# A change to a kernel

A Trainium2 kernel in Tile for eight cores. Each change is traced through the code before it is run; then its result is given, and at the end why.

## The inputs

From the reference program:

~~~python
D_MODEL = 1024
BATCH = 1
SEQ = 256
DEPTH = 1
N_HEADS = 8
HEAD_DIM = 64
ATTN_WIDTH = N_HEADS * HEAD_DIM
MOBA_BLOCK = 256
MOBA_TOPK = 3
Q_CHUNK = 64
NUM_BUCKETS = 32
MAX_DISTANCE = 128
POOL_WINDOWS = (2, 4, 8, 16)
POOL_GROUPS = 4
POOL_GROUP_DIM = 128
POOL_WIDTH = POOL_GROUPS * POOL_GROUP_DIM
N_BRANCHES = 2
IN_COLS = 3 * ATTN_WIDTH + POOL_WIDTH + N_BRANCHES * D_MODEL
N_EXPERTS = 32
TOP_K = 4
D_EXPERT = D_MODEL
SWIGLU_LIMIT = 7.0
SWIGLU_ALPHA = 1.702
EXPERT_BLOCK = 128
PLE_DIM = 256
RMS_EPS = 1e-6
kernel_name = "hybrid_moba_pool_moe_block"
_drawn_inputs = setup_float32
def setup_float32(seed: int = 0) -> dict:
    key = jax.random.key(0)
    ks = jax.random.split(key, 24)
    def nrm(k, shape, scale):
        return jax.random.normal(k, shape, jnp.float32) * scale
    D, E, F = D_MODEL, N_EXPERTS, D_EXPERT
    return {
        "x": nrm(ks[0], (BATCH, SEQ, D), 1.0),
        "p": nrm(ks[1], (DEPTH, BATCH, SEQ, PLE_DIM), 1.0),
        "rel_bias": nrm(ks[2], (NUM_BUCKETS, N_HEADS), 0.5),
        "norm_mix_g": 1.0 + nrm(ks[3], (DEPTH, D), 0.05),
        "w_in": nrm(ks[4], (DEPTH, D, IN_COLS), D ** -0.5),
        "pool_w": nrm(ks[5], (DEPTH, POOL_GROUPS, POOL_GROUP_DIM, POOL_GROUP_DIM), POOL_GROUP_DIM ** -0.5),
        "pool_scale": 1.0 + nrm(ks[6], (DEPTH, POOL_WIDTH), 0.1),
        "w_o_attn": nrm(ks[7], (DEPTH, ATTN_WIDTH, D), ATTN_WIDTH ** -0.5),
        "w_o_pool": nrm(ks[8], (DEPTH, POOL_WIDTH, D), POOL_WIDTH ** -0.5),
        "w_out": nrm(ks[9], (DEPTH, D, D), D ** -0.5),
        "norm_ffn_g": 1.0 + nrm(ks[10], (DEPTH, D), 0.05),
        "router_w": nrm(ks[11], (DEPTH, D, E), D ** -0.5),
        "router_b": nrm(ks[12], (DEPTH, E), 0.01),
        "w_gate_up": nrm(ks[13], (DEPTH, E, D, 2 * F), D ** -0.5),
        "b_gate_up": nrm(ks[14], (DEPTH, E, 2 * F), 0.02),
        "w_down": nrm(ks[15], (DEPTH, E, F, D), F ** -0.5),
        "b_down": nrm(ks[16], (DEPTH, E, D), 0.02),
        "norm_ple_g": 1.0 + nrm(ks[17], (DEPTH, D), 0.05),
        "w_ple_gate": nrm(ks[18], (DEPTH, D, D), D ** -0.5),
        "w_ple_proj": nrm(ks[19], (DEPTH, PLE_DIM, D), PLE_DIM ** -0.5),
        "norm_final_g": 1.0 + nrm(ks[20], (D,), 0.05),
    }
def setup_float32(seed=0):
    import zlib
    import numpy as np
    out = dict(_drawn_inputs(seed))
    spreads = {}
    factors = {'router_b': 2.729, 'b_gate_up': 6.04, 'b_down': 6.945, 'norm_ple_g': 7.255}
    for name, (base, spread) in spreads.items():
        noise = np.random.default_rng([zlib.crc32(name.encode()), seed]).standard_normal(out[name].shape)
        drawn = base * np.exp(spread * noise) if base else spread * noise
        out[name] = __import__('jax').numpy.asarray(drawn.astype(out[name].dtype))
    for name, factor in factors.items():
        out[name] = (out[name] * factor).astype(out[name].dtype)
    return out
def setup_inputs():
    return {k: jnp.asarray(v).astype(jnp.bfloat16) for k, v in setup_float32(0).items()}
~~~

## The kernel

This version passes the check below.

~~~python
import numpy as np
import concourse.bass as bass
from concourse import mybir
F32 = mybir.dt.float32
BF = mybir.dt.bfloat16
H16 = mybir.dt.float16
ALU = mybir.AluOpType
ACT = mybir.ActivationFunctionType
AX = mybir.AxisListType
AXES = ("core_a", "core_b", "hbm")
GROUPS = [list(range(8))]
EPS = 1e-6
CAP = 64
def input_shard_spec():
    return {
        "w_in": (None, None, AXES),
        "rel_bias": (None, AXES),
        "w_gate_up": (None, AXES, None, None),
        "b_gate_up": (None, AXES, None),
        "w_down": (None, AXES, None, None),
        "b_down": (None, AXES, None),
    }
def _bucket_onehot():
    n = np.arange(256)
    large = 16 + (np.log(np.maximum(n, 1).astype(np.float32) / 16) / np.log(8.0) * 16).astype(np.int32)
    bucket = np.where(n < 16, n, np.minimum(large, 31))
    oh = np.zeros((33, 512), np.float32)
    for j in range(255):
        oh[32, j] = 1.0
    for j in range(255, 511):
        oh[bucket[j - 255], j] = 1.0
    oh[32, 511] = 1.0
    return oh
def _pool_tables():
    tabs = np.zeros((8, 128, 3, 128), np.float32)
    for d in range(8):
        w = (2, 4, 8, 16)[d // 2]
        a = np.zeros((256, 256), np.float32)
        for t in range(256):
            a[t, max(0, t + 1 - w):t + 1] = 1.0 / min(t + 1, w)
            a[t, t] -= 1.0
        at = a.T
        tabs[d, :, 0] = at[0:128, 0:128]
        tabs[d, :, 1] = at[0:128, 128:256]
        tabs[d, :, 2] = at[128:256, 128:256]
    return tabs
def kernel(tc, ins, outs):
    with (
        tc.sbuf_pool(name="main", bufs=1) as sb,
        tc.sbuf_pool(name="wts", bufs=30) as wpool,
        tc.sbuf_pool(name="work", bufs=2) as work,
        tc.psum_pool(name="ps", bufs=8) as psum,
        tc.tile_pool(name="dr", bufs=1, space=bass.MemoryType.DRAM) as dram,
    ):
        with tc.manual_schedule(engines={mybir.EngineType.PE, mybir.EngineType.DVE, mybir.EngineType.Activation, mybir.EngineType.SP}):
            _body(tc, ins, outs, sb, wpool, work, psum, dram)
def _body(tc, ins, outs, sb, wpool, work, psum, dram):
    nc = tc.nc
    V, S, G, T, SP = nc.vector, nc.scalar, nc.gpsimd, nc.tensor, nc.sync
    import ml_dtypes
    bf16 = ml_dtypes.bfloat16
    id_dram = nc.inline_tensor(np.eye(128).astype(bf16), name="identity")
    oh_dram = nc.inline_tensor(_bucket_onehot().astype(bf16), name="bucket_onehot")
    pool_dram = nc.inline_tensor(_pool_tables().reshape(8 * 128, 384).astype(np.float16), name="pool_tables")
    def ps(shape, dt=F32):
        return psum.tile(shape, dt, tag="b", name="b")
    pid = nc.partition_id()
    idb = sb.tile([128, 128], BF, name="idb")
    S.dma_start(out=idb[:], in_=id_dram[:, :])
    xt = sb.tile([128, 2, 1024], BF, tag="t3", name="xt")
    xv = ins["x"][0].rearrange("(a p) c -> p a c", p=128)
    for a in range(2):
        SP.dma_start(out=xt[:, a, :], in_=xv[:, a, :])
    gv = sb.tile([28, 128], BF, name="gv")
    S.dma_start(out=gv[0:8, :], in_=ins["norm_mix_g"][0].rearrange("(k p) -> k p", p=128))
    S.dma_start(out=gv[8:16, :], in_=ins["norm_ple_g"][0].rearrange("(k p) -> k p", p=128))
    S.dma_start(out=gv[16:24, :], in_=ins["norm_ffn_g"][0].rearrange("(k p) -> k p", p=128))
    S.dma_start(out=gv[24:28, :], in_=ins["pool_scale"][0].rearrange("(k p) -> k p", p=128))
    rb = sb.tile([33, 1], BF, name="rb")
    V.memset(rb[32:33, :], -1.0e30)
    S.dma_start(out=rb[0:32, :], in_=ins["rel_bias"][:, :])
    S.preload_act_table_set("natural_log_exp_and_others")
    stream = []
    def after(i, name, reason):
        tc.add_manual_dep(i.ins, name, mybir.DependencyInfo(mybir.DependencyClass.Sync, mybir.DependencyReason.DATA), reason=reason)
    def bulk(out, in_, hold=None):
        i = SP.dma_start(out=out, in_=in_)
        if hold is not None:
            after(i, hold, "let the last exchange go first")
        if len(stream) >= 3:
            after(i, stream[-3].ins.name, "limit bulk loads in flight")
        stream.append(i)
    oh = sb.tile([33, 512], BF, name="oh")
    SP.dma_start(out=oh[:], in_=oh_dram[:, :])
    wv = ins["w_in"][0].rearrange("(k p) c -> p k c", p=128)
    win = []
    for h in range(2):
        t = wpool.tile([128, 4, 512], BF, tag="w", name="w")
        for k in range(2):
            SP.dma_start(out=t[:, 2 * k:2 * k + 2, :], in_=wv[:, 4 * h + 2 * k:4 * h + 2 * k + 2, :])
        win.append(t)
    gu_w, dn_w = {}, {}
    def gu_pieces():
        for P in range(2):
            for n in range(4):
                for kh in range(2):
                    for e in range(2):
                        t = wpool.tile([128, 4, 512], BF, tag="w", name="w")
                        src = ins["w_gate_up"][0, 2 * P + e].rearrange("(k p) f -> p k f", p=128)
                        bulk(t[:], src[:, 4 * kh:4 * kh + 4, 512 * n:512 * n + 512])
                        gu_w[P, n, e, kh] = t
                        yield
    gu_it = gu_pieces()
    def more(n=1):
        for _ in range(n):
            next(gu_it)
    ones32 = sb.tile([128, 1], F32, name="ones32")
    V.memset(ones32[:], 1.0)
    oneb = sb.tile([128, 128], BF, name="oneb")
    V.memset(oneb[:], 1.0)
    epst = sb.tile([128, 1], F32, name="epst")
    V.memset(epst[:], EPS)
    upb = sb.tile([128, 128], BF, name="upb")
    G.affine_select(out=upb[:], in_=oneb[:], pattern=[[1, 128]], compare_op=ALU.is_gt, fill=0.0, base=0, channel_multiplier=-1)
    acc = sb.tile([128, 2, 1024], BF, name="acc")
    G.memset(acc[:], 0.0)
    iota = sb.tile([128, 64], F32, name="iota")
    G.iota(iota[:], pattern=[[1, 64]], base=0, channel_multiplier=0, allow_small_or_imprecise_dtypes=True)
    id32 = sb.tile([128, 128], F32, name="id32")
    idh = sb.tile([128, 128], H16, name="idh")
    q32 = sb.tile([128, 4, 32], F32, name="q32")
    ea = sb.tile([128, 2, 32], BF, name="ea")
    sel = sb.tile([128, 8, 64], BF, name="sel")
    def rsqrt_mean(out, ssum, n):
        S.activation(out, ssum, ACT.Ln, bias=epst[0:n, :], scale=1.0 / 1024)
        S.activation(out, out, ACT.Exp, scale=-0.5)
    hankel_d = dram.tile([1, 512], BF, name="hankel_d")
    bvec = sb.tile([1, 512], BF, name="bvec")
    more()
    pt = sb.tile([128, 3, 128], H16, name="pt")
    SP.dma_start(out=pt[:].rearrange("p a b -> p (a b)"), in_=pool_dram[bass.ds(pid * 128, 128), :])
    more()
    tps = []
    for k2 in range(4):
        tp = ps([128, 2, 256], BF)
        for kk in range(2):
            for a in range(2):
                T.transpose(tp[:, kk, 128 * a:128 * a + 128], xt[:, a, 128 * (2 * k2 + kk):128 * (2 * k2 + kk) + 128], idb[:])
        tps.append(tp)
    gT = sb.tile([128, 28], F32, name="gT")
    gps = ps([128, 28], BF)
    T.transpose(gps[:], gv[:], idb[0:28, 0:28])
    V.tensor_copy(gT[:], gps[:])
    bps = ps([1, 512])
    T.matmul(bps[:], lhsT=rb[:], rhs=oh[:], start=True, stop=True)
    xT = sb.tile([128, 8, 256], H16, tag="t4", name="xT")
    for k2 in range(4):
        if k2 % 2 == 0:
            V.tensor_tensor(out=xT[:, 2 * k2:2 * k2 + 2, :], in0=tps[k2][:], in1=gT[:, 2 * k2:2 * k2 + 2].unsqueeze(2).to_broadcast([128, 2, 256]), op=ALU.mult)
        else:
            for kk in range(2):
                S.activation(xT[:, 2 * k2 + kk, :], tps[k2][:, kk, :], ACT.Copy, scale=gT[:, 2 * k2 + kk:2 * k2 + kk + 1])
    V.tensor_copy(bvec[:], bps[:])
    V.tensor_copy(idh[:], idb[:])
    V.tensor_copy(id32[:], idb[:])
    ssq = sb.tile([128, 2], F32, name="ssq")
    rst = sb.tile([128, 2], F32, name="rst")
    junk = sb.tile([128, 2, 1024], BF, tag="t1", name="junk")
    for a in range(2):
        S.activation(junk[:, a, :], xt[:, a, :], ACT.Square, accum_out=ssq[:, a:a + 1])
    rsqrt_mean(rst[:], ssq[:], 128)
    SP.dma_start(out=hankel_d[:, :], in_=bvec[:])
    more(2)
    hk = sb.tile([128, 2, 256], BF, name="hk")
    hd = hankel_d[:, :]
    SP.dma_start(out=hk[:], in_=bass.AP(hd.tensor, hd.offset, [[1, 128], [128, 2], [1, 256]]))
    more()
    woa = sb.tile([64, 8, 2, 64], BF, name="woa")
    wop = sb.tile([128, 4, 2, 64], BF, name="wop")
    for h in range(2):
        SP.dma_start(out=woa[:, :, h, :], in_=ins["w_o_attn"][0].rearrange("(k p) (h c) -> p k h c", p=64, h=2)[:, :, h, bass.ds(pid * 64, 64)])
        more()
        SP.dma_start(out=wop[:, :, h, :], in_=ins["w_o_pool"][0].rearrange("(k p) (h c) -> p k h c", p=128, h=2)[:, :, h, bass.ds(pid * 64, 64)])
        more()
    pw = sb.tile([128, 4, 2, 128], BF, name="pw")
    SP.dma_start(out=pw[64:128], in_=ins["pool_w"][0].rearrange("g (j p) d -> p g j d", p=64))
    more()
    wout = sb.tile([128, 1024], BF, name="wout")
    for h in range(2):
        SP.dma_start(out=wout[64 * h:64 * h + 64, :], in_=ins["w_out"][0, 512 * h:512 * h + 512, :][bass.ds(pid * 64, 64), :])
        more()
    xo = sb.tile([128, 256], BF, name="xo")
    pown = sb.tile([32, 256], BF, name="pown")
    pov = ins["p"][0, 0].rearrange("(a r) c -> a r c", a=2)
    for q in range(4):
        for a in range(2):
            SP.dma_start(out=xo[32 * q + 16 * a:32 * q + 16 * a + 16, :],
                         in_=ins["x"][0, 128 * a:128 * a + 128, 256 * q:256 * q + 256][bass.ds(pid * 16, 16), :])
        more()
    rw = sb.tile([128, 8, 32], BF, name="rw")
    SP.dma_start(out=rw[:], in_=ins["router_w"][0].rearrange("(k p) e -> p k e", p=128))
    gffn = sb.tile([128, 256], BF, name="gffn")
    gfin = sb.tile([128, 256], BF, name="gfin")
    gf = ins["norm_ffn_g"][0, :]
    SP.dma_start(out=gffn[:], in_=bass.AP(gf.tensor, gf.offset, [[256, 4], [0, 32], [1, 256]]))
    rbias = sb.tile([32, 32], BF, name="rbias")
    SP.dma_start(out=rbias[:], in_=ins["router_b"][0:1, :].to_broadcast([32, 32]))
    more()
    bgu = sb.tile([128, 2048], BF, name="bgu")
    G.memset(bgu[:], 0.0)
    SP.dma_start(out=bgu[0:4, :], in_=ins["b_gate_up"][0])
    SP.dma_start(out=bgu[4:8, 0:1024], in_=ins["b_down"][0])
    more()
    gf = ins["norm_final_g"][:]
    SP.dma_start(out=gfin[:], in_=bass.AP(gf.tensor, gf.offset, [[256, 4], [0, 32], [1, 256]]))
    for a in range(2):
        SP.dma_start(out=pown[16 * a:16 * a + 16, :], in_=pov[a][bass.ds(pid * 16, 16), :])
    for _ in gu_it:
        pass
    wproj = sb.tile([128, 2, 1024], BF, name="wproj")
    wpg = {}
    def load_wpg(i, hold=None):
        wpg[i] = wpool.tile([128, 2, 1024], BF, tag="w", name="w")
        bulk(wpg[i][:], ins["w_ple_gate"][0].rearrange("(k p) f -> p k f", p=128)[:, 2 * i:2 * i + 2, :], hold)
    for q in range(4):
        for P in range(2):
            for e in range(2):
                t = wpool.tile([128, 8, 256], BF, tag="w", name="w")
                src = ins["w_down"][0, 2 * P + e].rearrange("(k p) f -> p k f", p=128)
                last = (q, P, e) == (3, 1, 1)
                for ks in (slice(0, 4), slice(4, 8)) if last else (slice(0, 8),):
                    bulk(t[:, ks], src[:, ks, 256 * q:256 * q + 256])
                dn_w[q, P, e] = t
        if q == 2:
            load_wpg(0)
    load_wpg(1)
    load_wpg(2)
    pj = sb.tile([128, 2, 512], H16, tag="t5", name="pj")
    pps = [ps([128, 512]) for a in range(2)]
    for k in range(8):
        for a in range(2):
            T.matmul(pps[a][:], lhsT=xT[:, k, 128 * a:128 * a + 128], rhs=win[k // 4][:, k % 4, :], start=(k == 0), stop=(k == 7))
    S.activation(pj[:, 0, :], pps[0][:], ACT.Copy, scale=rst[:, 0:1])
    V.tensor_scalar(out=pj[:, 1, :], in0=pps[1][:], scalar1=rst[:, 1:2], scalar2=None, op0=ALU.mult)
    rc = sb.tile([128, 8, 2, 64], H16, name="rc")
    with tc.collective(replica_groups=GROUPS, shared_outs=[rc[:]], sems=1) as cc:
        (sem,) = cc.sems
        cc.remote_dma_broadcast_einops(rc[:], pj[:], remote_sem=sem, rearrange="R p a (S c) -> S p R a c")
        cc.wait_inc(sem, 16, acquire=[rc[:]])
    r32 = sb.tile([128, 32], F32, name="r32")
    V.tensor_reduce(out=r32[:], in_=idb[:].rearrange("p (r j) -> p j r", r=4), axis=AX.X, op=ALU.add)
    V.tensor_copy(q32[:], r32[:].unsqueeze(1).to_broadcast([128, 4, 32]))
    V.memset(ea[:], 0.0)
    r16 = sb.tile([128, 16], F32, name="r16")
    V.tensor_reduce(out=r16[:], in_=idb[:].rearrange("p (r j) -> p j r", r=8), axis=AX.X, op=ALU.add)
    for a in range(2):
        V.tensor_copy(ea[:, a, 16 * a:16 * a + 16], r16[:])
    V.tensor_copy(sel[:], idb[:, 0:8].unsqueeze(2).to_broadcast([128, 8, 64]))
    qk = sb.tile([64, 2, 256], H16, name="qk")
    qkp = ps([64, 2, 256], H16)
    for r in range(2):
        for a in range(2):
            T.transpose(qkp[:, r, 128 * a:128 * a + 128], rc[:, r, a, :], idh[:])
    V.tensor_copy(qk[:], qkp[:])
    sp_ = ps([128, 2, 256])
    for a in range(2):
        T.matmul(sp_[:, a, :], lhsT=qk[:, 0, 128 * a:128 * a + 128], rhs=qk[:, 1, :], start=True, stop=True)
    sc = sb.tile([128, 2, 256], F32, tag="t6", name="sc")
    V.scalar_tensor_tensor(out=sc[:], in0=sp_[:], scalar=0.125, in1=hk[:, :, ::-1], op0=ALU.mult, op1=ALU.add)
    mx = sb.tile([128, 2], F32, name="mx")
    V.tensor_reduce(out=mx[:], in_=sc[:], axis=AX.X, op=ALU.max, negate=True)
    pr = sb.tile([128, 2, 256], H16, name="pr")
    sm = sb.tile([128, 2], F32, name="sm")
    for a in range(2):
        S.activation(pr[:, a, :], sc[:, a, :], ACT.Exp, bias=mx[:, a:a + 1], accum_out=sm[:, a:a + 1])
    rs = sb.tile([128, 2], F32, name="rs")
    V.reciprocal(rs[:], sm[:])
    for a in range(2):
        V.tensor_scalar(out=pr[:, a, :], in0=pr[:, a, :], scalar1=rs[:, a:a + 1], scalar2=None, op0=ALU.mult)
    ptp = ps([128, 3, 128], H16)
    for i, (a, kt) in enumerate(((0, 0), (1, 0), (1, 1))):
        T.transpose(ptp[:, i, :], pr[:, a, 128 * kt:128 * kt + 128], idh[:])
    pT = sb.tile([128, 3, 128], H16, name="pT")
    V.tensor_copy(pT[:], ptp[:])
    ap_ = ps([128, 256])
    T.matmul(ap_[0:64, 0:128], lhsT=rc[:, 2, 0, :], rhs=pT[:, 0, :], start=True, stop=True)
    T.matmul(ap_[0:64, 128:256], lhsT=rc[:, 2, 0, :], rhs=pT[:, 1, :], start=True, stop=False)
    T.matmul(ap_[0:64, 128:256], lhsT=rc[:, 2, 1, :], rhs=pT[:, 2, :], start=False, stop=True)
    T.matmul(ap_[64:128, 0:128], lhsT=rc[:, 3, 0, :], rhs=pt[:, 0, :], start=True, stop=True)
    T.matmul(ap_[64:128, 128:256], lhsT=rc[:, 3, 0, :], rhs=pt[:, 1, :], start=True, stop=False)
    T.matmul(ap_[64:128, 128:256], lhsT=rc[:, 3, 1, :], rhs=pt[:, 2, :], start=False, stop=True)
    am = sb.tile([128, 256], H16, name="am")
    V.tensor_copy(am[:], ap_[:])
    ag = sb.tile([128, 8, 256], H16, tag="t1", name="ag")
    with tc.collective(replica_groups=GROUPS, shared_outs=[ag[:]], sems=1) as cc:
        (sem,) = cc.sems
        cc.remote_dma_broadcast_einops(ag[:], am[:], remote_sem=sem, repeat="R p f -> S p R f")
        cc.wait_inc(sem, 16, acquire=[ag[:]])
    sg = sb.tile([128, 2, 256], F32, tag="t7", name="sg")
    for b in range(2):
        gp = ps([128, 256], H16)
        for h in range(2):
            for a in range(2):
                T.transpose(gp[64 * h:64 * h + 64, 128 * a:128 * a + 128], rc[:, 4 + 2 * b + h, a, :], idh[:])
        S.activation(sg[:, b, :], gp[:], ACT.Exp, scale=-1.0)
    S.activation(sg[:], sg[:], ACT.Ln, bias=ones32[:, 0:1])
    S.activation(sg[:], sg[:], ACT.Exp, scale=-1.0)
    pl = sb.tile([128, 4, 256], H16, tag="t5", name="pl")
    for g2 in range(2):
        plp = ps([128, 2, 256])
        for gg in range(2):
            g = 2 * g2 + gg
            for j in range(2):
                T.matmul(plp[:, gg, :], lhsT=pw[64:128, g, j, :], rhs=ag[64:128, 2 * g + j, :], start=(j == 0), stop=(j == 1))
        V.tensor_tensor(out=pl[:, 2 * g2:2 * g2 + 2, :], in0=plp[:], in1=gT[:, 24 + 2 * g2:26 + 2 * g2].unsqueeze(2).to_broadcast([128, 2, 256]), op=ALU.mult)
    oa = ps([128, 256])
    for r in range(8):
        T.matmul(oa[:], lhsT=woa[:, r].rearrange("p h c -> p (h c)"), rhs=ag[0:64, r, :], start=(r == 0), stop=(r == 7))
    op = ps([128, 256])
    for g in range(4):
        T.matmul(op[:], lhsT=wop[:, g].rearrange("p h c -> p (h c)"), rhs=pl[:, g, :], start=(g == 0), stop=(g == 3))
    m0 = sb.tile([128, 256], F32, name="m0")
    V.tensor_tensor(out=m0[:], in0=oa[:], in1=sg[:, 0, :], op=ALU.mult)
    m1 = sb.tile([128, 256], F32, name="m1")
    V.tensor_tensor(out=m1[:], in0=op[:], in1=sg[:, 1, :], op=ALU.mult)
    mT = sb.tile([128, 256], H16, name="mT")
    V.tensor_tensor(out=mT[:], in0=m0[:], in1=m1[:], op=ALU.add)
    x2p = sb.tile([128, 2, 1024], H16, tag="t3", name="x2p")
    for a in range(2):
        for n in range(2):
            xp = ps([128, 512])
            T.matmul(xp[:], lhsT=mT[:, 128 * a:128 * a + 128], rhs=wout[:, 512 * n:512 * n + 512], start=True, stop=True)
            if n == 0:
                V.tensor_copy(x2p[:, a, 512 * n:512 * n + 512], xp[:])
            else:
                S.activation(x2p[:, a, 512 * n:512 * n + 512], xp[:], ACT.Copy)
    rwf = sb.tile([128, 8, 32], F32, name="rwf")
    V.tensor_tensor(out=rwf[:], in0=rw[:], in1=gT[:, 16:24].unsqueeze(2).to_broadcast([128, 8, 32]), op=ALU.mult)
    rx = sb.tile([128, 4, 2, 256], H16, tag="t2", name="rx")
    with tc.collective(replica_groups=GROUPS, shared_outs=[rx[:]], sems=1) as cc:
        (sem,) = cc.sems
        for q in range(4):
            cc.remote_dma_broadcast_einops(rx[:, q], x2p[:, :, 256 * q:256 * q + 256], remote_sem=sem, rearrange="R (S j) a c -> S (R j) a c")
        cc.wait_inc(sem, 64, acquire=[rx[:]])
    x2s = ps([128, 256])
    for a in range(2):
        for q in range(4):
            T.matmul(x2s[32 * q:32 * q + 32, :], lhsT=ea[:, a, :], rhs=rx[:, q, a, :], start=(a == 0), stop=(a == 1), skip_group_check=True, tile_position=(0, 32 * q))
    x2 = sb.tile([128, 256], F32, name="x2")
    V.tensor_tensor(out=x2[:], in0=x2s[:], in1=xo[:], op=ALU.add)
    def own_rstd(src, nm):
        j2 = work.tile([128, 256], BF, name="j2")
        s1 = sb.tile([128, 1], F32, name="s1" + nm)
        S.activation(j2[:], src, ACT.Square, accum_out=s1[:])
        sp2 = ps([128, 1])
        T.matmul(sp2[:], lhsT=q32[:].rearrange("p a b -> p (a b)"), rhs=s1[:], start=True, stop=True)
        r1 = sb.tile([128, 1], F32, name="r1" + nm)
        rsqrt_mean(r1[:], sp2[:], 128)
        return r1
    r2 = own_rstd(x2[:], "ffn")
    hf = sb.tile([128, 256], BF, name="hf")
    V.scalar_tensor_tensor(out=hf[:], in0=x2[:], scalar=r2[:], in1=gffn[:], op0=ALU.mult, op1=ALU.mult)
    xTp = ps([128, 2, 128])
    for h in range(2):
        T.transpose(xTp[:, h, :], x2[:, 128 * h:128 * h + 128], id32[:])
    x2T = sb.tile([128, 2, 128], F32, name="x2T")
    V.tensor_copy(x2T[:], xTp[:])
    lp = ps([32, 32])
    for q in range(4):
        for h in range(2):
            T.matmul(lp[:], lhsT=x2T[:, h, 32 * q:32 * q + 32], rhs=rwf[:, 2 * q + h, :], start=(q + h == 0), stop=(q == 3 and h == 1))
    lg = sb.tile([32, 32], F32, name="lg")
    V.scalar_tensor_tensor(out=lg[:], in0=lp[:], scalar=r2[0:32, :], in1=rbias[:], op0=ALU.mult, op1=ALU.add)
    t8 = sb.tile([32, 8], F32, name="t8")
    V.max(out=t8[:], in_=lg[:])
    i8 = sb.tile([32, 8], mybir.dt.uint32, name="i8")
    V.max_index(out=i8[:], in_max=t8[:], in_values=lg[:])
    i8f = sb.tile([32, 8], F32, name="i8f")
    V.tensor_copy(i8f[:], i8[:])
    nm = sb.tile([32, 1], F32, name="nm")
    V.tensor_scalar(out=nm[:], in0=t8[:, 0:1], scalar1=-1.0, scalar2=None, op0=ALU.mult)
    eg = sb.tile([32, 4], F32, name="eg")
    es = sb.tile([32, 1], F32, name="es")
    S.activation(eg[:], t8[:, 0:4], ACT.Exp, bias=nm[:], accum_out=es[:])
    S.preload_act_table_set("silu_and_others")
    er = sb.tile([32, 1], F32, name="er")
    V.reciprocal(er[:], es[:])
    V.tensor_scalar(out=eg[:], in0=eg[:], scalar1=er[:], scalar2=None, op0=ALU.mult)
    wr = sb.tile([32, 32], F32, name="wr")
    for i in range(4):
        if i == 0:
            V.tensor_scalar(out=wr[:], in0=iota[0:32, 0:32], scalar1=i8f[:, 0:1], scalar2=eg[:, 0:1], op0=ALU.is_equal, op1=ALU.mult)
        else:
            wt_ = work.tile([32, 32], F32, name="wt_")
            V.tensor_scalar(out=wt_[:], in0=iota[0:32, 0:32], scalar1=i8f[:, i:i + 1], scalar2=eg[:, i:i + 1], op0=ALU.is_equal, op1=ALU.mult)
            V.tensor_tensor(out=wr[:], in0=wr[:], in1=wt_[:], op=ALU.add)
    hfa = sb.tile([128, 2, 1024], BF, tag="t1", name="hfa")
    wra = sb.tile([128, 2, 32], F32, name="wra")
    with tc.collective(replica_groups=GROUPS, shared_outs=[hfa[:], wra[:]], sems=1) as cc:
        (sem,) = cc.sems
        for q in range(4):
            cc.remote_dma_broadcast_einops(hfa[:, :, 256 * q:256 * q + 256], hf[32 * q:32 * q + 32, :], remote_sem=sem, repeat="R (a j) c -> S (R j) a c", sizes={"a": 2})
        cc.remote_dma_broadcast_einops(wra[:], wr[:], remote_sem=sem, repeat="R (a j) c -> S (R j) a c", sizes={"a": 2})
        cc.wait_inc(sem, 80, acquire=[hfa[:], wra[:]])
    vpid = V.partition_id()
    wl = sb.tile([128, 2, 4], F32, name="wl")
    V.tensor_copy(wl[:], wra[:, :, bass.ds(vpid * 4, 4)])
    mk = sb.tile([128, 2, 4], BF, name="mk")
    V.tensor_scalar(out=mk[:], in0=wl[:], scalar1=0.0, scalar2=None, op0=ALU.is_gt)
    cp = ps([128, 2, 4])
    T.matmul(cp[:, 0, :], lhsT=upb[:], rhs=mk[:, 0, :], start=True, stop=True)
    T.matmul(cp[:, 1, :], lhsT=oneb[:], rhs=mk[:, 0, :], start=True, stop=False)
    T.matmul(cp[:, 1, :], lhsT=upb[:], rhs=mk[:, 1, :], start=False, stop=True)
    cnp = ps([128, 4])
    for a in range(2):
        T.matmul(cnp[:], lhsT=oneb[:], rhs=mk[:, a, :], start=(a == 0), stop=(a == 1))
    cnt = sb.tile([1, 5], mybir.dt.int32, name="cnt")
    pos = sb.tile([128, 2, 4], F32, name="pos")
    big = sb.tile([128, 2, 4], F32, name="big")
    V.tensor_scalar(out=big[:], in0=mk[:], scalar1=-1000.0, scalar2=1000.0, op0=ALU.mult, op1=ALU.add)
    V.tensor_tensor(out=pos[:], in0=cp[:], in1=big[:], op=ALU.add)
    one = sb.tile([128, 2, 4, 64], BF, name="one")
    onw = sb.tile([128, 2, 4, 64], BF, name="onw")
    for a in range(2):
        V.tensor_tensor(out=one[:, a], in0=iota[:].unsqueeze(1).to_broadcast([128, 4, 64]), in1=pos[:, a].unsqueeze(2).to_broadcast([128, 4, 64]), op=ALU.is_equal)
        V.tensor_tensor(out=onw[:, a], in0=one[:, a], in1=wl[:, a].unsqueeze(2).to_broadcast([128, 4, 64]), op=ALU.mult)
    V.tensor_copy(cnt[:, 0:4], cnp[0:1, :])
    V.tensor_reduce(out=cnt[:, 4:5], in_=cnp[0:1, :], axis=AX.X, op=ALU.max)
    hg = sb.tile([128, 8, 256], BF, tag="t4", name="hg")
    for k2 in range(4):
        gp2 = ps([128, 2, 256])
        for kk in range(2):
            for a in range(2):
                T.matmul(gp2[:, kk, :], lhsT=hfa[:, a, 128 * (2 * k2 + kk):128 * (2 * k2 + kk) + 128], rhs=one[:, a].rearrange("p e s -> p (e s)"), start=(a == 0), stop=(a == 1))
        if k2 % 2 == 0:
            V.tensor_copy(hg[:, 2 * k2:2 * k2 + 2, :], gp2[:])
        else:
            S.activation(hg[:, 2 * k2:2 * k2 + 2, :], gp2[:], ACT.Copy)
    cw = sb.tile([128, 2, 256], BF, name="cw")
    most = nc.values_load(cnt[0:1, 4:5], min_val=0, max_val=256)
    cwp = ps([128, 2, 256], BF)
    for P in range(2):
        for a in range(2):
            T.transpose(cwp[:, P, 128 * a:128 * a + 128], onw[:, a, 2 * P:2 * P + 2, :].rearrange("p e s -> p (e s)"), idb[:])
    V.tensor_copy(cw[:], cwp[:])
    hT = {}
    for P in range(2):
        hT[P] = sb.tile([128, 8, 128], BF, tag=f"t{6 + P}", name=f"hT{P}")
    def swiglu(gu, m):
        gl = work.tile([128, 256], F32, name="gl")
        V.tensor_scalar(out=gl[0:m, :], in0=gu[0:m, 0::2], scalar1=7.0, scalar2=None, op0=ALU.min)
        ln = work.tile([128, 256], F32, name="ln")
        V.tensor_scalar(out=ln[0:m, :], in0=gu[0:m, 1::2], scalar1=1.0, scalar2=8.0, op0=ALU.add, op1=ALU.min)
        si = work.tile([128, 256], F32, name="si")
        S.activation(si[0:m, :], gl[0:m, :], ACT.Silu, scale=1.702)
        hd_ = work.tile([128, 256], BF, name="hd_")
        V.scalar_tensor_tensor(out=hd_[0:m, :], in0=ln[0:m, :], scalar=-6.0, in1=si[0:m, :], op0=ALU.max, op1=ALU.mult)
        return hd_
    def gate_up(P, n):
        gu = ps([128, 512])
        for k in range(9):
            for e in range(2):
                ge = 2 * P + e
                o = gu[64 * e:64 * e + 64, :]
                if k < 8:
                    T.matmul(o, lhsT=hg[:, k, 64 * ge:64 * ge + 64], rhs=gu_w[P, n, e, k // 4][:, k % 4, :], start=(k == 0), stop=False, skip_group_check=True)
                else:
                    T.matmul(o, lhsT=sel[:, ge, :], rhs=bgu[:, 512 * n:512 * n + 512], start=False, stop=True, skip_group_check=True)
        return swiglu(gu, 128)
    def hidden_T(P, n, hd_):
        htp = ps([128, 2, 128], BF)
        for i in range(2):
            T.transpose(htp[:, i, :], hd_[:, 128 * i:128 * i + 128], idb[:])
        S.activation(hT[P][:, 2 * n:2 * n + 2, :], htp[:], ACT.Copy, scale=1.0 / 1.702)
    prev = None
    for P in range(2):
        for n in range(4):
            hd_ = gate_up(P, n)
            if prev is not None:
                hidden_T(*prev)
            prev = (P, n, hd_)
    ple = {}
    def down(q, P, paired):
        yp = ps([128, 256])
        def mm(e, k):
            o = yp[64 * e:64 * e + 64, :]
            if k == 0:
                T.matmul(o, lhsT=sel[:, 4 + 2 * P + e, :], rhs=bgu[:, 256 * q:256 * q + 256], start=True, stop=False, skip_group_check=True)
            else:
                T.matmul(o, lhsT=hT[P][:, k - 1, 64 * e:64 * e + 64], rhs=dn_w[q, P, e][:, k - 1, :], start=False, stop=(k == 8), skip_group_check=True)
        order = [(e, k) for k in range(9) for e in range(2)] if paired else [(e, k) for e in range(2) for k in range(9)]
        for e, k in order:
            mm(e, k)
        yb = work.tile([128, 256], BF, tag=f"yb{P}", name="yb")
        ple["yb"] = V.tensor_copy(yb[:], yp[:])
        return yb
    mo = sb.tile([128, 4, 2, 256], BF, tag="t3", name="mo")
    rm = [sb.tile([128, 2, 256], BF, name=f"rm{q}") for q in range(4)]
    def combine(q, yb):
        cb = [ps([128, 256]) for a in range(2)]
        for a in range(2):
            T.matmul(cb[a][:], lhsT=idb[:], rhs=acc[:, a, 256 * q:256 * q + 256], start=True, stop=False)
        for P in range(2):
            for a in range(2):
                T.matmul(cb[a][:], lhsT=cw[:, P, 128 * a:128 * a + 128], rhs=yb[P][:], start=False, stop=(P == 1))
        V.tensor_copy(mo[:, q, 0], cb[0][:])
        S.activation(mo[:, q, 1], cb[1][:], ACT.Copy)
    def own_scale(s1, nm):
        sp2 = ps([128, 1])
        T.matmul(sp2[:], lhsT=q32[:].rearrange("p a b -> p (a b)"), rhs=s1[:], start=True, stop=True)
        r1 = sb.tile([128, 1], F32, name="r1" + nm)
        rsqrt_mean(r1[:], sp2[:], 128)
        return r1
    x3 = sb.tile([128, 256], F32, name="x3")
    hpT = sb.tile([128, 4, 2, 32], BF, name="hpT")
    s3 = sb.tile([128, 1], F32, name="s3")
    j3 = sb.tile([128, 256], BF, name="j3")
    def ple_sum(q):
        if q == 0:
            ple["gz"] = ps([128, 256])
        qs = slice(32 * q, 32 * q + 32)
        xs = ps([128, 256])
        for a in range(2):
            T.matmul(xs[qs, :], lhsT=ea[:, a, :], rhs=rm[q][:, a, :], start=(a == 0), stop=(a == 1), skip_group_check=True, tile_position=(0, 32 * q))
        V.tensor_tensor(out=x3[qs, :], in0=xs[qs, :], in1=x2[qs, :], op=ALU.add)
        S.activation(j3[qs, :], x3[qs, :], ACT.Square, accum_out=s3[qs, :])
    def ple_transpose(q):
        qs = slice(32 * q, 32 * q + 32)
        hpp = ps([128, 2, 32])
        for h in range(2):
            T.transpose(hpp[:, h, :], x3[qs, 128 * h:128 * h + 128], id32[qs, qs])
        V.tensor_tensor(out=hpT[:, q], in0=hpp[:], in1=gneg[:, 2 * q:2 * q + 2].unsqueeze(2).to_broadcast([128, 2, 32]), op=ALU.mult)
    def ple_gate(q):
        if q == 3:
            ple["r3"] = own_scale(s3, "ple")
        for h in range(2):
            for n in range(4):
                T.matmul(ple["gz"][32 * n:32 * n + 32, :], lhsT=hpT[:, q, h, :], rhs=wpg[q][:, h, 256 * n:256 * n + 256], start=(q + h == 0), stop=(q == 3 and h == 1), skip_group_check=True, tile_position=(0, 32 * n))
    def overflow(e, wa, wb, hx, cx):
        flat = [t[:].rearrange("p a b -> p (a b)") for t in (wa, wb, hx, cx)]
        hTx = flat[2][:, 0:1536].rearrange("p (k s) -> p k s", k=8)
        bias = flat[2][:, 1536:2048]
        cwx = flat[3][:, 0:512].rearrange("p (m t) -> p m t", m=2)
        ybx = flat[3][:, 512:1024].rearrange("p (m t) -> p m t", m=2)
        selx = flat[3][:, 1024:1152].rearrange("p (m t) -> p m t", m=2)
        sizes = ((0, 128), (128, 64))
        pe = work.tile([128, 2, 1], F32, name="pe")
        V.tensor_copy(pe[:], pos[:, :, bass.ds(e, 1)])
        we = work.tile([128, 2, 1], F32, name="we")
        V.tensor_copy(we[:], wl[:, :, bass.ds(e, 1)])
        for j in range(2):
            V.tensor_copy(selx[:, j:j + 1, :], sel[:, bass.ds(e + 4 * j, 1), :])
        for b in range(3):
            pb = work.tile([128, 2, 1], F32, name="pb")
            V.tensor_scalar(out=pb[:], in0=pe[:], scalar1=-float(CAP + 64 * b), scalar2=None, op0=ALU.add)
            for a in range(2):
                V.tensor_scalar(out=one[:, a, b, :], in0=iota[:], scalar1=pb[:, a, :], scalar2=None, op0=ALU.is_equal)
                V.tensor_scalar(out=onw[:, a, b, :], in0=one[:, a, b, :], scalar1=we[:, a, :], scalar2=None, op0=ALU.mult)
        for k in range(8):
            gx = ps([128, 192])
            for a in range(2):
                T.matmul(gx[:], lhsT=hfa[:, a, 128 * k:128 * k + 128], rhs=one[:, a, 0:3].rearrange("p e s -> p (e s)"), start=(a == 0), stop=(a == 1))
            V.tensor_copy(hg[:, k, 0:192], gx[:])
        for i, (o, m) in enumerate(sizes):
            cp2 = ps([128, 256], BF)
            for a in range(2):
                T.transpose(cp2[0:m, 128 * a:128 * a + 128], onw[:, a].rearrange("p e s -> p (e s)")[:, o:o + m], idb[:])
            V.tensor_copy(cwx[0:m, i, :], cp2[0:m, :])
        srcu = ins["w_gate_up"][0, bass.ds(e, 1)].rearrange("o (k p) f -> p (o k) f", p=128)
        with tc.For_i(0, 4) as n:
            for h, t in enumerate((wa, wb)):
                G.dma_start(out=t[:], in_=srcu[:, 4 * h:4 * h + 4, bass.ds(n * 512, 512)])
            V.tensor_copy(bias, bgu[:, bass.ds(n * 512, 512)])
            for o, m in sizes:
                gu = ps([128, 512])
                for j in range(0, m, 64):
                    T.matmul(gu[j:j + 64, :], lhsT=selx[:, 0, :], rhs=bias, start=True, stop=False, skip_group_check=True)
                for k in range(8):
                    T.matmul(gu[0:m, :], lhsT=hg[:, k, o:o + m], rhs=(wa, wb)[k // 4][:, k % 4, :], start=False, stop=(k == 7), skip_group_check=True)
                hd_ = swiglu(gu, m)
                htp = ps([128, 2, 128], BF)
                for i in range(2):
                    T.transpose(htp[:, i, 0:m], hd_[0:m, 128 * i:128 * i + 128], idb[0:m, 0:m])
                S.activation(hTx[:, bass.ds(n * 2, 2), o:o + m], htp[:, :, 0:m], ACT.Copy, scale=1.0 / 1.702)
        srcd = ins["w_down"][0, bass.ds(e, 1)].rearrange("o (k p) f -> p (o k) f", p=128)
        with tc.For_i(0, 4) as q:
            t = flat[0].rearrange("p (k f) -> p k f", k=8)
            G.dma_start(out=t, in_=srcd[:, :, bass.ds(q * 256, 256)])
            V.tensor_copy(bias[:, 0:256], bgu[:, bass.ds(q * 256, 256)])
            for i, (o, m) in enumerate(sizes):
                yp = ps([128, 256])
                for j in range(0, m, 64):
                    T.matmul(yp[j:j + 64, :], lhsT=selx[:, 1, :], rhs=bias[:, 0:256], start=True, stop=False, skip_group_check=True)
                for k in range(8):
                    T.matmul(yp[0:m, :], lhsT=hTx[:, k, o:o + m], rhs=t[:, k, :], start=False, stop=(k == 7), skip_group_check=True)
                V.tensor_copy(ybx[0:m, i, :], yp[0:m, :])
            for a in range(2):
                cb = ps([128, 256])
                for i, (o, m) in enumerate(sizes):
                    T.matmul(cb[:], lhsT=cwx[0:m, i, 128 * a:128 * a + 128], rhs=ybx[0:m, i, :], start=(i == 0), stop=(i == 1))
                V.tensor_tensor(out=acc[:, a, bass.ds(q * 256, 256)], in0=cb[:], in1=acc[:, a, bass.ds(q * 256, 256)], op=ALU.add)
    hidden_T(*prev)
    with tc.If(most > CAP):
        spare = [wpool.tile([128, 4, 512], BF, tag="w", name="w") for _ in range(4)]
        with tc.For_i(0, 4) as e:
            have = nc.values_load(cnt[0:1, bass.ds(e, 1)], min_val=0, max_val=256)
            with tc.If(have > CAP):
                overflow(e, *spare)
    with tc.collective(replica_groups=GROUPS, shared_outs=[r[:] for r in rm], sems=4) as cc:
        def send(q):
            cc.remote_dma_broadcast_einops(rm[q][:], mo[:, q], remote_sem=cc.sems[q], rearrange="R (S j) a c -> S (R j) a c")
        def recv(q):
            cc.wait_inc(cc.sems[q], 16, acquire=[rm[q][:]])
        y0 = down(0, 0, True)
        ybs = {0: y0, 1: down(0, 1, True)}
        S.preload_act_table_set("natural_log_exp_and_others")
        gneg = sb.tile([128, 8], F32, name="gneg")
        V.tensor_scalar(out=gneg[:], in0=gT[:, 8:16], scalar1=-1.0, scalar2=None, op0=ALU.mult)
        pTp = ps([128, 2, 32], BF)
        for k in range(2):
            T.transpose(pTp[:, k, :], pown[:, 128 * k:128 * k + 128], idb[0:32, 0:32])
        poT = sb.tile([128, 2, 32], BF, name="poT")
        V.tensor_copy(poT[:], pTp[:])
        def finish(q, ybs):
            combine(q, ybs)
            send(q)
            recv(q)
        y0 = down(1, 0, True)
        finish(0, ybs)
        ybs = {0: y0, 1: down(1, 1, True)}
        y0 = down(2, 0, True)
        finish(1, ybs)
        ple_sum(0)
        ybs = {0: y0, 1: down(2, 1, True)}
        ple_transpose(0)
        y0 = down(3, 0, True)
        ple_gate(0)
        finish(2, ybs)
        ple_sum(1)
        ybs = {0: y0, 1: down(3, 1, False)}
        hold = ple["yb"].ins.name
        finish(3, ybs)
        ple_transpose(1)
        ple_sum(2)
        ple_gate(1)
        ple_transpose(2)
        ple_gate(2)
        load_wpg(3, hold)
        for k in range(2):
            bulk(wproj[:, k, :], ins["w_ple_proj"][0][128 * k:128 * k + 128, :])
    ple_sum(3)
    ple_transpose(3)
    ple_gate(3)
    sgz = sb.tile([128, 256], F32, name="sgz")
    S.activation(sgz[:], ple["gz"][:], ACT.Exp, scale=ple["r3"][:])
    S.activation(sgz[:], sgz[:], ACT.Ln, bias=ones32[:, 0:1])
    S.activation(sgz[:], sgz[:], ACT.Exp, scale=-1.0)
    ppp = ps([128, 256])
    for k in range(2):
        for n in range(4):
            T.matmul(ppp[32 * n:32 * n + 32, :], lhsT=poT[:, k, :], rhs=wproj[:, k, 256 * n:256 * n + 256], start=(k == 0), stop=(k == 1), skip_group_check=True, tile_position=(0, 32 * n))
    x4 = sb.tile([128, 256], F32, name="x4")
    V.tensor_tensor(out=x4[:], in0=ppp[:], in1=sgz[:], op=ALU.mult)
    V.tensor_tensor(out=x4[:], in0=x4[:], in1=x3[:], op=ALU.add)
    s4 = sb.tile([128, 1], F32, name="s4")
    S.activation(j3[:], x4[:], ACT.Square, accum_out=s4[:])
    fo = sb.tile([128, 256], BF, name="fo")
    V.tensor_tensor(out=fo[:], in0=x4[:], in1=gfin[:], op=ALU.mult)
    r4 = own_scale(s4, "fin")
    fa = sb.tile([128, 2, 1024], BF, tag="t2", name="fa")
    ra = sb.tile([128, 2, 1], F32, name="ra")
    with tc.collective(replica_groups=GROUPS, shared_outs=[fa[:], ra[:]], sems=2) as cc:
        for q in range(4):
            cc.remote_dma_broadcast_einops(fa[:, :, 256 * q:256 * q + 256], fo[32 * q:32 * q + 32, :], remote_sem=cc.sems[0], repeat="R (a j) c -> S (R j) a c", sizes={"a": 2})
        cc.remote_dma_broadcast_einops(ra[:], r4[0:32, :], remote_sem=cc.sems[1], repeat="R (a j) c -> S (R j) a c", sizes={"a": 2})
        cc.wait_inc(cc.sems[0], 64, acquire=[fa[:]])
        cc.wait_inc(cc.sems[1], 16, acquire=[ra[:]])
    fs = sb.tile([128, 2, 1024], BF, tag="t4", name="fs")
    ov = outs[0][0].rearrange("(a p) c -> p a c", p=128)
    V.tensor_scalar(out=fs[:, 0, :], in0=fa[:, 0, :], scalar1=ra[:, 0, :], scalar2=None, op0=ALU.mult)
    SP.dma_start(out=ov[:, 0, :], in_=fs[:, 0, :])
    S.activation(fs[:, 1, :], fa[:, 1, :], ACT.Copy, scale=ra[:, 1, :])
    S.dma_start(out=ov[:, 1, :], in_=fs[:, 1, :])
~~~

## The check

Each version is built for the chip and then run in the instruction-level simulator with its race detector on. The run must end, and the outputs must be finite and agree with the reference within bounds. A version can fail by a data race, a semaphore race, a deadlock, NaN or inf, wrong values, a read of memory that it has not written, or a refusal by the build. The simulator fills memory that was never written with NaN and refuses most reads of bytes that still belong to an earlier tile. Tile gives a tile its slot at its first write; tiles of one tag take their slots in the order in which the code first writes them, while other ready work may be reordered; a deadlock over slots is found when the kernel is built. The race detector takes semaphore waits and drains, with what follows from them, as order. Queue order serves between TensorE's matmuls and transposes, except in the row-tile case below; on another engine it does not order a compute instruction's write after an earlier compute instruction's read, whatever the distance. It also counts as data races, when nothing orders them, two engines on one PSUM bank and 32-partition quadrant, reads included; two matmuls from different row tiles of one tiling mode into one bank and quadrant; and two Pool instructions in which different Q7 cores both read or both write the same 16 partitions, the cores being counted from each operand's start partition. A wait on an engine's compute instruction covers its earlier compute instructions. Most reads of SBUF or PSUM bytes last written under another tensor's name are refused, padding included.

## Change 1, to the kernel above

~~~diff
--- before.py
+++ after.py
@@ -122,8 +122,6 @@
     V.memset(epst[:], EPS)
     upb = sb.tile([128, 128], BF, name="upb")
     G.affine_select(out=upb[:], in_=oneb[:], pattern=[[1, 128]], compare_op=ALU.is_gt, fill=0.0, base=0, channel_multiplier=-1)
-    acc = sb.tile([128, 2, 1024], BF, name="acc")
-    G.memset(acc[:], 0.0)
     iota = sb.tile([128, 64], F32, name="iota")
     G.iota(iota[:], pattern=[[1, 64]], base=0, channel_multiplier=0, allow_small_or_imprecise_dtypes=True)
     id32 = sb.tile([128, 128], F32, name="id32")
@@ -137,6 +135,10 @@
     hankel_d = dram.tile([1, 512], BF, name="hankel_d")
     bvec = sb.tile([1, 512], BF, name="bvec")
     more()
+    bgu = sb.tile([128, 2048], BF, name="bgu")
+    G.memset(bgu[:], 0.0)
+    SP.dma_start(out=bgu[0:4, :], in_=ins["b_gate_up"][0])
+    SP.dma_start(out=bgu[4:8, 0:1024], in_=ins["b_down"][0])
     pt = sb.tile([128, 3, 128], H16, name="pt")
     SP.dma_start(out=pt[:].rearrange("p a b -> p (a b)"), in_=pool_dram[bass.ds(pid * 128, 128), :])
     more()
@@ -175,17 +177,18 @@
     hd = hankel_d[:, :]
     SP.dma_start(out=hk[:], in_=bass.AP(hd.tensor, hd.offset, [[1, 128], [128, 2], [1, 256]]))
     more()
-    woa = sb.tile([64, 8, 2, 64], BF, name="woa")
-    wop = sb.tile([128, 4, 2, 64], BF, name="wop")
+    mixw = sb.tile([128, 2048], BF, tag="u8", name="mixw")
+    woa = mixw[0:64, 0:1024].rearrange("p (k h c) -> p k h c", k=8, h=2)
+    pw = mixw[:, 0:1024].rearrange("p (g j d) -> p g j d", g=4, j=2)
+    wop = mixw[:, 1024:1536].rearrange("p (k h c) -> p k h c", k=4, h=2)
     for h in range(2):
         SP.dma_start(out=woa[:, :, h, :], in_=ins["w_o_attn"][0].rearrange("(k p) (h c) -> p k h c", p=64, h=2)[:, :, h, bass.ds(pid * 64, 64)])
         more()
         SP.dma_start(out=wop[:, :, h, :], in_=ins["w_o_pool"][0].rearrange("(k p) (h c) -> p k h c", p=128, h=2)[:, :, h, bass.ds(pid * 64, 64)])
         more()
-    pw = sb.tile([128, 4, 2, 128], BF, name="pw")
     SP.dma_start(out=pw[64:128], in_=ins["pool_w"][0].rearrange("g (j p) d -> p g j d", p=64))
     more()
-    wout = sb.tile([128, 1024], BF, name="wout")
+    wout = sb.tile([128, 1024], BF, tag="t4", name="wout")
     for h in range(2):
         SP.dma_start(out=wout[64 * h:64 * h + 64, :], in_=ins["w_out"][0, 512 * h:512 * h + 512, :][bass.ds(pid * 64, 64), :])
         more()
@@ -206,18 +209,12 @@
     rbias = sb.tile([32, 32], BF, name="rbias")
     SP.dma_start(out=rbias[:], in_=ins["router_b"][0:1, :].to_broadcast([32, 32]))
     more()
-    bgu = sb.tile([128, 2048], BF, name="bgu")
-    G.memset(bgu[:], 0.0)
-    SP.dma_start(out=bgu[0:4, :], in_=ins["b_gate_up"][0])
-    SP.dma_start(out=bgu[4:8, 0:1024], in_=ins["b_down"][0])
-    more()
     gf = ins["norm_final_g"][:]
     SP.dma_start(out=gfin[:], in_=bass.AP(gf.tensor, gf.offset, [[256, 4], [0, 32], [1, 256]]))
     for a in range(2):
         SP.dma_start(out=pown[16 * a:16 * a + 16, :], in_=pov[a][bass.ds(pid * 16, 16), :])
     for _ in gu_it:
         pass
-    wproj = sb.tile([128, 2, 1024], BF, name="wproj")
     wpg = {}
     def load_wpg(i, hold=None):
         wpg[i] = wpool.tile([128, 2, 1024], BF, tag="w", name="w")
@@ -256,6 +253,18 @@
     for a in range(2):
         V.tensor_copy(ea[:, a, 16 * a:16 * a + 16], r16[:])
     V.tensor_copy(sel[:], idb[:, 0:8].unsqueeze(2).to_broadcast([128, 8, 64]))
+    bias_gu = sb.tile([128, 2, 2048], BF, name="bias_gu")
+    bias_dn = sb.tile([128, 2, 1024], BF, name="bias_dn")
+    def spread(dst, base, P, n):
+        bp = ps([128, 512])
+        for e in range(2):
+            T.matmul(bp[64 * e:64 * e + 64, :], lhsT=sel[:, base + 2 * P + e, :], rhs=bgu[:, 512 * n:512 * n + 512], start=True, stop=True, skip_group_check=True)
+        if n % 2 == 0:
+            V.tensor_copy(dst[:, P, 512 * n:512 * n + 512], bp[:])
+        else:
+            S.activation(dst[:, P, 512 * n:512 * n + 512], bp[:], ACT.Copy)
+    for n in range(4):
+        spread(bias_gu, 0, 0, n)
     qk = sb.tile([64, 2, 256], H16, name="qk")
     qkp = ps([64, 2, 256], H16)
     for r in range(2):
@@ -319,9 +328,9 @@
     op = ps([128, 256])
     for g in range(4):
         T.matmul(op[:], lhsT=wop[:, g].rearrange("p h c -> p (h c)"), rhs=pl[:, g, :], start=(g == 0), stop=(g == 3))
-    m0 = sb.tile([128, 256], F32, name="m0")
+    m0 = sb.tile([128, 256], F32, tag="t10", name="m0")
     V.tensor_tensor(out=m0[:], in0=oa[:], in1=sg[:, 0, :], op=ALU.mult)
-    m1 = sb.tile([128, 256], F32, name="m1")
+    m1 = sb.tile([128, 256], F32, tag="t11", name="m1")
     V.tensor_tensor(out=m1[:], in0=op[:], in1=sg[:, 1, :], op=ALU.mult)
     mT = sb.tile([128, 256], H16, name="mT")
     V.tensor_tensor(out=mT[:], in0=m0[:], in1=m1[:], op=ALU.add)
@@ -334,6 +343,13 @@
                 V.tensor_copy(x2p[:, a, 512 * n:512 * n + 512], xp[:])
             else:
                 S.activation(x2p[:, a, 512 * n:512 * n + 512], xp[:], ACT.Copy)
+    for n in range(4):
+        spread(bias_gu, 0, 1, n)
+    for P in range(2):
+        for n in range(2):
+            spread(bias_dn, 4, P, n)
+    acc = sb.tile([128, 2, 1024], BF, tag="u8", name="acc")
+    G.memset(acc[:], 0.0)
     rwf = sb.tile([128, 8, 32], F32, name="rwf")
     V.tensor_tensor(out=rwf[:], in0=rw[:], in1=gT[:, 16:24].unsqueeze(2).to_broadcast([128, 8, 32]), op=ALU.mult)
     rx = sb.tile([128, 4, 2, 256], H16, tag="t2", name="rx")
@@ -446,7 +462,11 @@
     hT = {}
     for P in range(2):
         hT[P] = sb.tile([128, 8, 128], BF, tag=f"t{6 + P}", name=f"hT{P}")
-    def swiglu(gu, m):
+    def swiglu(gp, m, bias=None):
+        gu = gp
+        if bias is not None:
+            gu = sb.tile([128, 512], F32, tag="t9", name="gb")
+            V.tensor_tensor(out=gu[:], in0=gp[:], in1=bias, op=ALU.add)
         gl = work.tile([128, 256], F32, name="gl")
         V.tensor_scalar(out=gl[0:m, :], in0=gu[0:m, 0::2], scalar1=7.0, scalar2=None, op0=ALU.min)
         ln = work.tile([128, 256], F32, name="ln")
@@ -458,15 +478,11 @@
         return hd_
     def gate_up(P, n):
         gu = ps([128, 512])
-        for k in range(9):
+        for k in range(8):
             for e in range(2):
                 ge = 2 * P + e
-                o = gu[64 * e:64 * e + 64, :]
-                if k < 8:
-                    T.matmul(o, lhsT=hg[:, k, 64 * ge:64 * ge + 64], rhs=gu_w[P, n, e, k // 4][:, k % 4, :], start=(k == 0), stop=False, skip_group_check=True)
-                else:
-                    T.matmul(o, lhsT=sel[:, ge, :], rhs=bgu[:, 512 * n:512 * n + 512], start=False, stop=True, skip_group_check=True)
-        return swiglu(gu, 128)
+                T.matmul(gu[64 * e:64 * e + 64, :], lhsT=hg[:, k, 64 * ge:64 * ge + 64], rhs=gu_w[P, n, e, k // 4][:, k % 4, :], start=(k == 0), stop=(k == 7), skip_group_check=True)
+        return swiglu(gu, 128, bias_gu[:, P, 512 * n:512 * n + 512])
     def hidden_T(P, n, hd_):
         htp = ps([128, 2, 128], BF)
         for i in range(2):
@@ -482,17 +498,11 @@
     ple = {}
     def down(q, P, paired):
         yp = ps([128, 256])
-        def mm(e, k):
-            o = yp[64 * e:64 * e + 64, :]
-            if k == 0:
-                T.matmul(o, lhsT=sel[:, 4 + 2 * P + e, :], rhs=bgu[:, 256 * q:256 * q + 256], start=True, stop=False, skip_group_check=True)
-            else:
-                T.matmul(o, lhsT=hT[P][:, k - 1, 64 * e:64 * e + 64], rhs=dn_w[q, P, e][:, k - 1, :], start=False, stop=(k == 8), skip_group_check=True)
-        order = [(e, k) for k in range(9) for e in range(2)] if paired else [(e, k) for e in range(2) for k in range(9)]
+        order = [(e, k) for k in range(8) for e in range(2)] if paired else [(e, k) for e in range(2) for k in range(8)]
         for e, k in order:
-            mm(e, k)
+            T.matmul(yp[64 * e:64 * e + 64, :], lhsT=hT[P][:, k, 64 * e:64 * e + 64], rhs=dn_w[q, P, e][:, k, :], start=(k == 0), stop=(k == 7), skip_group_check=True)
         yb = work.tile([128, 256], BF, tag=f"yb{P}", name="yb")
-        ple["yb"] = V.tensor_copy(yb[:], yp[:])
+        V.tensor_tensor(out=yb[:], in0=yp[:], in1=bias_dn[:, P, 256 * q:256 * q + 256], op=ALU.add)
         return yb
     mo = sb.tile([128, 4, 2, 256], BF, tag="t3", name="mo")
     rm = [sb.tile([128, 2, 256], BF, name=f"rm{q}") for q in range(4)]
@@ -503,7 +513,7 @@
         for P in range(2):
             for a in range(2):
                 T.matmul(cb[a][:], lhsT=cw[:, P, 128 * a:128 * a + 128], rhs=yb[P][:], start=False, stop=(P == 1))
-        V.tensor_copy(mo[:, q, 0], cb[0][:])
+        ple["mo"] = V.tensor_copy(mo[:, q, 0], cb[0][:])
         S.activation(mo[:, q, 1], cb[1][:], ACT.Copy)
     def own_scale(s1, nm):
         sp2 = ps([128, 1])
@@ -599,6 +609,7 @@
                 for i, (o, m) in enumerate(sizes):
                     T.matmul(cb[:], lhsT=cwx[0:m, i, 128 * a:128 * a + 128], rhs=ybx[0:m, i, :], start=(i == 0), stop=(i == 1))
                 V.tensor_tensor(out=acc[:, a, bass.ds(q * 256, 256)], in0=cb[:], in1=acc[:, a, bass.ds(q * 256, 256)], op=ALU.add)
+    y0 = down(0, 0, True)
     hidden_T(*prev)
     with tc.If(most > CAP):
         spare = [wpool.tile([128, 4, 512], BF, tag="w", name="w") for _ in range(4)]
@@ -611,7 +622,6 @@
             cc.remote_dma_broadcast_einops(rm[q][:], mo[:, q], remote_sem=cc.sems[q], rearrange="R (S j) a c -> S (R j) a c")
         def recv(q):
             cc.wait_inc(cc.sems[q], 16, acquire=[rm[q][:]])
-        y0 = down(0, 0, True)
         ybs = {0: y0, 1: down(0, 1, True)}
         S.preload_act_table_set("natural_log_exp_and_others")
         gneg = sb.tile([128, 8], F32, name="gneg")
@@ -638,20 +648,21 @@
         finish(2, ybs)
         ple_sum(1)
         ybs = {0: y0, 1: down(3, 1, False)}
-        hold = ple["yb"].ins.name
         finish(3, ybs)
+        hold = ple["mo"].ins.name
         ple_transpose(1)
         ple_sum(2)
         ple_gate(1)
         ple_transpose(2)
         ple_gate(2)
         load_wpg(3, hold)
+        wproj = wpool.tile([128, 2, 1024], BF, tag="w", name="w")
         for k in range(2):
             bulk(wproj[:, k, :], ins["w_ple_proj"][0][128 * k:128 * k + 128, :])
     ple_sum(3)
     ple_transpose(3)
     ple_gate(3)
-    sgz = sb.tile([128, 256], F32, name="sgz")
+    sgz = sb.tile([128, 256], F32, tag="t11", name="sgz")
     S.activation(sgz[:], ple["gz"][:], ACT.Exp, scale=ple["r3"][:])
     S.activation(sgz[:], sgz[:], ACT.Ln, bias=ones32[:, 0:1])
     S.activation(sgz[:], sgz[:], ACT.Exp, scale=-1.0)
@@ -659,7 +670,7 @@
     for k in range(2):
         for n in range(4):
             T.matmul(ppp[32 * n:32 * n + 32, :], lhsT=poT[:, k, :], rhs=wproj[:, k, 256 * n:256 * n + 256], start=(k == 0), stop=(k == 1), skip_group_check=True, tile_position=(0, 32 * n))
-    x4 = sb.tile([128, 256], F32, name="x4")
+    x4 = sb.tile([128, 256], F32, tag="t10", name="x4")
     V.tensor_tensor(out=x4[:], in0=ppp[:], in1=sgz[:], op=ALU.mult)
     V.tensor_tensor(out=x4[:], in0=x4[:], in1=x3[:], op=ALU.add)
     s4 = sb.tile([128, 1], F32, name="s4")
~~~

### Trace

1. The hunks, in diff order:
- `acc` and its `G.memset` leave the early part.
- `bgu`, its memset and two SP loads move ahead of `pt`.
- `woa`, `pw` and `wop` become views of one `mixw` [128,2048] tile, tag `u8`.
- `wout` takes tag `t4`.
- The old `bgu` block goes with one `more()`. The fixed `wproj` goes.
- `bias_gu`, `bias_dn` and `spread` appear, with four calls before `qk`.
- `m0`/`m1` take tags `t10`/`t11`.
- Eight more `spread` calls follow `x2p`, then `acc` under `u8`.
- `swiglu` gains a bias add into `gb`, tag `t9`.
- `gate_up` and `down` lose the bias matmul.
- `hold` comes from `ple["mo"]`.
- `down(0, 0, True)` moves before `hidden_T(*prev)`.
- `wproj` moves to `wpool`, tag `w`.
- `sgz`/`x4` take `t11`/`t10`.

2. `mixw` views. Columns 0:1024 on partitions 0–63 are `woa`: 8·2·64 = 1024. The same columns on 64–127 are `pw`: 4·2·128 = 1024, and both its write and its reads say `pw[64:128...]`. Columns 1024:1536 are `wop`: 4·2·64 = 512. Is an unwritten byte read? `woa` is filled by h = 0 and 1, `wop` by h = 0 and 1 on all partitions, `pw` in one DMA. Columns 1536:2048 are never written and no view names them. The regions do not overlap.

3. `acc` under `u8`. Its first write, `G.memset(acc[:], 0.0)`, comes in code after the `plp`, `oa` and `op` matmuls, the last readers of `mixw`. The slot passes over then, and the memset covers all 2·1024 columns before `combine` or `overflow` reads `acc`. Pool is outside the manual engine set, and nothing that feeds those matmuls depends on this memset, so no cycle forms.

4. `wout` under `t4`. The order of first writes is `xT`, `wout`, `hg`, `fs`. The `wout` DMAs stand before the `pps` matmuls, which still read `xT`. Does SP, in its written order, wait on something that needs SP further on? The last `xT` reader is `pps` at k = 7. It needs `win` (SP, earlier), `xT` (from `tps`, `gT`; `xt` SP earlier, `gv` and `idb` on ACT), and PSUM slots: `tps` 4, `gps`, `bps`, `pps` 2, eight in all. Every SP load it needs precedes `wout`. Evacuation of `pps` uses `rst`, which needs only `xt` and `epst`. SP therefore stalls for a while and resumes. `hg` is first written after the `xp` matmuls have read `wout`. The cost is time alone.

5. `bgu` earlier. The memset and the DMAs onto rows 0:4 and 4:8 are ordered by Tile as writes to one tile. With `more()` called once less, the remainder of the generator's 32 pieces is drained by `for _ in gu_it`; no `next` can overrun.

6. `spread`. `sel[p, j, :]` equals `idb[p, j]`, so the lhsT `sel[:, base + 2 * P + e, :]` picks row base+2P+e. For P=0, e=0, base 0 that is row 0; for P=1, e=1, base 4 it is row 7, the last `b_down` row. For `bias_gu`, n = 0..3 covers 2048 columns; for `bias_dn`, n = 0, 1 covers 1024, where rows 4:8 hold data. The two matmuls write partitions 0–63 and 64–127 of one bank, with `start=True` each; the Trainium skill's PSUM page says the clear touches only the quadrants written, so the second does not disturb the first. Copies by V (even n) or S (odd n) go to bf16 SBUF; the values are bf16 biases times 1, hence exact. `sel` is written just before the first call, and `bgu` was loaded early. First reads: `bias_gu` P=0 and P=1 are both full before `gate_up`; `bias_dn` is full before `down`.

7. PSUM rotation around `spread`. Each bank is evacuated by V or S at once in their written order, with no later instruction needed; eight slots suffice.

8. `swiglu`. `gb` is [128,512] fp32. `V.tensor_tensor` takes one PSUM input and one SBUF input, which is legal. Its readers `gl` and `ln` run on V before the next `gb` add, and Tile adds the release wait. The `overflow` call passes no bias, keeps its own bias matmuls and reads PSUM as earlier. `gate_up` now ends at `stop=(k == 7)`, starting at k = 0; each 64-row half has its own quadrants. `down` likewise uses hT[P][:, k] for k = 0..7, also in the unpaired order.

9. `down(0, 0)` before the last `hidden_T`. Are all of `hT[0]`'s slices written? The loop calls `hidden_T(0, 3)` after `gate_up(1, 0)`, so yes; the pending one is (1, 3). The `dn_w[0, 0, e]` tiles are the 35th and 36th `w` tiles, needing the slots of the earliest `gu` tiles, long read. `y0` lives across the `If`, but `overflow` uses no `yb` tag. `yb0` has two slots, with at most y(0,0) and y(1,0) live before `finish(0)`.

10. `wpool`. Order: 2 `win`, 32 `gu`, 16 `dn`, 3 `wpg`, 4 spare, `wpg[3]`, `wproj`: 59 tiles on 30 slots. `wproj`, the 59th, needs 29 earlier ones released; 34 are spent once `gate_up` ends. It is read by `ppp` after both bulk loads. The `hold` for `wpg[3]` is the `mo` copy of `finish(3)`, set before use; V does that copy with no need of `wpg[3]`, whose first reader is `ple_gate(3)`.

11. `t10`/`t11`. `m0` and `m1` are last read by the `mT` add, long before `sgz` and `x4`; all are [128,256] fp32. The name `t8` already belongs to a tile of its own, and the diff uses `u8`, so no unintended sharing.

12. Space, per partition, small tiles rounded up to 32 bytes. Added: 8192 + 4096 + 2048 = 14336. Saved: `wout` 2048, shared fp32 pairs 2048, `wproj` 4096, the `u8` sharing 9216 − 4096 = 5120; total 13312. Net +1024. Full sum: `wts` 30·4096 = 122880; `main` about 78336, including u8, t1–t4 at 4096 each, `bgu` 4096, `rm` 4096 and the 12288 of bias tiles; `work` 2·5344 = 10688. That is 211904 against about 208 KiB, the usable figure on the skill's SBUF page. It fits by about 1 KiB, narrowly.

13. Weighing. No fault is found that any schedule must meet. The riskiest new access is the `wout` DMA into the slot of `xT` ahead of the code of its readers; it closes because `T.matmul(pps[a][:], lhsT=xT[...]` needs only loads that SP issues earlier. The narrow space sum is the remaining doubt. The version is expected to pass.

Verdict before the run: it passes the check (chance of passing: 84 in 100).

### Result

The version passed the check.

## Why change 1 passed

A near version deadlocked:

~~~text
concourse.bass_interp.DeadlockException: Deadlock detected!
Tile t8_578 (needed by I-579, InstMax from kernel.py::391) is waiting for a slot of tag 't8' (without tag= or offset=, a tile's tag is its name) of pool 'main' (bufs=1); all of that tag's slots are held by acc_529.
Tile w_297 (needed by I-298, InstDMACopy from kernel.py::87) is waiting for a slot of tag 'w' (without tag= or offset=, a tile's tag is its name) of pool 'wts' (bufs=30); all of that tag's slots are held by w_156, w_164, w_210, w_212, w_216, w_220, w_223, w_226, w_229, w_232, w_236, w_239, w_245, w_249, w_253, w_257, w_266, w_271, w_273, w_275, w_277, w_279, w_281, w_283, w_285, w_287, w_289, w_291, w_293, w_295.
[cut]
~~~

From that version to this one:

~~~diff
--- before.py
+++ after.py
@@ -178,5 +178,5 @@
     SP.dma_start(out=hk[:], in_=bass.AP(hd.tensor, hd.offset, [[1, 128], [128, 2], [1, 256]]))
     more()
-    mixw = sb.tile([128, 2048], BF, tag="t8", name="mixw")
+    mixw = sb.tile([128, 2048], BF, tag="u8", name="mixw")
     woa = mixw[0:64, 0:1024].rearrange("p (k h c) -> p k h c", k=8, h=2)
     pw = mixw[:, 0:1024].rearrange("p (g j d) -> p g j d", g=4, j=2)
@@ -349,5 +349,5 @@
         for n in range(2):
             spread(bias_dn, 4, P, n)
-    acc = sb.tile([128, 2, 1024], BF, tag="t8", name="acc")
+    acc = sb.tile([128, 2, 1024], BF, tag="u8", name="acc")
     G.memset(acc[:], 0.0)
     rwf = sb.tile([128, 8, 32], F32, name="rwf")
~~~

The easiest place to break is the tag shared by `mixw` and `acc`. In Tile, a tile without `tag=` takes its name as tag (printed in the message), and `main` has `bufs=1`. The kernel already has `t8 = sb.tile([32, 8], F32, name="t8")`, written by `V.max(out=t8[:], in_=lg[:])`.

The near version put `mixw` and `acc` under `tag="t8"`. Three tiles then shared one slot, first written in the order `mixw`, `acc`, `t8`. `acc` is still read in `combine`, by `rhs=acc[:, a, 256 * q:256 * q + 256]`, which comes after the routing that needs `t8`. So the routing waits for `acc` and `acc` waits for work behind the routing. The message says exactly this: `t8_578`, needed by `InstMax`, waits while `acc_529` holds the slot. The stalled `w_297` likely follows, since `gate_up` needs the routing before it can free weight tiles.

With `tag="u8"` the slot holds only `mixw`, then `acc`. The readers of `mixw` are the `plp`, `oa` and `op` matmuls, all coded before `G.memset(acc[:], 0.0)`, and none depends on it. The `t4` sharing closes likewise: the `pps` reads of `xT` need no load that SP issues after `wout`.

On a chip. No chip run of this version is shown, and a pass in the simulator leaves that open.

The trace in hindsight. The forecast was right. Step 11 decided it: "The name `t8` already belongs to a tile of its own, and the diff uses `u8`". Step 3 supplies the other half, that the readers of `mixw` end before the memset of `acc`. The step did not spell out the cycle through `combine` that the near version shows.

Two statements are inexact, without harm to the verdict. Step 10 lists all 16 `dn` tiles ahead of the three `wpg` tiles, but `load_wpg(0)` runs at `q == 2`, before the last four `dn` tiles; the count of 59 stands. Step 13 says that the `pps` matmuls need only SP loads, but `xT` also needs `gv` and `idb`, which ACT loads, as step 4 says. The space sum in step 12 recounts to 122880 + 78336 + 10688 = 211904, which is about 900 bytes below about 212,800, and the net growth to 14336 − 13312 = 1024. The pass settles the doubt left in step 13 over space, and the slot hand-overs of `t4`, `u8` and `w` at build.

To carry over. When a change gives tiles a shared tag in a pool with `bufs=1`, compare the tag with every untagged tile's name, and check that each holder's last reader does not depend on a tile that comes later under the same tag.
